# A change to a kernel

A Trainium2 kernel in Tile for eight cores. Each change is traced through the code before it is run; then its result is given, and at the end why.

## The inputs

From the reference program:

~~~python
D_MODEL = 1024
BATCH = 1
SEQ = 256
DEPTH = 1
SB_HEAD_DIM = 64
SB_WIDTH = D_MODEL
SB_HEADS = SB_WIDTH // SB_HEAD_DIM
QUERY_BLOCK = 128
ML_HEADS = 4
ML_WIDTH = D_MODEL
ML_HEAD_DIM = ML_WIDTH // ML_HEADS
ML_CHUNK = 64
CONV_WIDTH = 4
N_EXPERTS = 32
TOP_K = 4
D_FF = D_MODEL
SWIGLU_LIMIT = 7.0
SWIGLU_ALPHA = 1.702
MOE_BLOCK = 128
N_MOD = 6
EPS = 1e-6
IN_SPLIT = (SB_WIDTH, SB_WIDTH, SB_WIDTH, 2 * ML_WIDTH, ML_WIDTH, ML_WIDTH, ML_HEADS, ML_HEADS, D_MODEL, D_MODEL)
N_IN = 3 * SB_WIDTH + 4 * ML_WIDTH + 2 * ML_HEADS + 2 * D_MODEL
kernel_name = "hybrid_stickbreak_mlstm_moe_adaln"
_drawn_inputs = setup_float32
def setup_float32(seed: int = 0) -> dict:
    key = jax.random.key(0)
    ks = jax.random.split(key, 24)
    f32 = jnp.float32
    nrm = lambda k, shape, s: jax.random.normal(k, shape, f32) * s
    return {
        "x": nrm(ks[0], (BATCH, SEQ, D_MODEL), 1.0),
        "c": nrm(ks[1], (BATCH, D_MODEL), 1.0),
        "ada_w": nrm(ks[2], (DEPTH, D_MODEL, N_MOD * D_MODEL), 0.2 * D_MODEL ** -0.5),
        "ada_b": nrm(ks[3], (DEPTH, N_MOD * D_MODEL), 0.02),
        "norm1_g": 1.0 + nrm(ks[4], (DEPTH, D_MODEL), 0.02),
        "w_in": nrm(ks[5], (DEPTH, D_MODEL, N_IN), D_MODEL ** -0.5),
        "conv_w": nrm(ks[6], (DEPTH, CONV_WIDTH, 2 * ML_WIDTH), CONV_WIDTH ** -0.5),
        "conv_b": nrm(ks[7], (DEPTH, 2 * ML_WIDTH), 0.02),
        "ml_b_i": nrm(ks[8], (DEPTH, ML_HEADS), 0.1),
        "ml_b_f": jnp.broadcast_to(jnp.linspace(3.0, 6.0, ML_HEADS, dtype=f32), (DEPTH, ML_HEADS))
                   + nrm(ks[9], (DEPTH, ML_HEADS), 0.1),
        "ml_norm_g": 1.0 + nrm(ks[10], (DEPTH, ML_WIDTH), 0.02),
        "w_branch_a": nrm(ks[11], (DEPTH, SB_WIDTH, D_MODEL), SB_WIDTH ** -0.5),
        "w_branch_b": nrm(ks[12], (DEPTH, ML_WIDTH, D_MODEL), ML_WIDTH ** -0.5),
        "w_out": nrm(ks[13], (DEPTH, D_MODEL, D_MODEL), D_MODEL ** -0.5),
        "norm2_g": 1.0 + nrm(ks[14], (DEPTH, D_MODEL), 0.02),
        "router_w": nrm(ks[15], (DEPTH, D_MODEL, N_EXPERTS), D_MODEL ** -0.5),
        "router_b": nrm(ks[16], (DEPTH, N_EXPERTS), 0.01),
        "expert_w1": nrm(ks[17], (DEPTH, N_EXPERTS, D_MODEL, 2 * D_FF), D_MODEL ** -0.5),
        "expert_b1": nrm(ks[18], (DEPTH, N_EXPERTS, 2 * D_FF), 0.01),
        "expert_w2": nrm(ks[19], (DEPTH, N_EXPERTS, D_FF, D_MODEL), D_FF ** -0.5),
        "expert_b2": nrm(ks[20], (DEPTH, N_EXPERTS, D_MODEL), 0.01),
        "final_g": 1.0 + nrm(ks[21], (D_MODEL,), 0.02),
    }
def setup_float32(seed=0):
    import zlib
    import numpy as np
    out = dict(_drawn_inputs(seed))
    spreads = {}
    factors = {'ada_b': 3.565,
     'norm1_g': 8.0,
     'conv_w': 3.561,
     'conv_b': 200.0,
     'ml_b_i': 200.0,
     'ml_b_f': 3.798,
     'ml_norm_g': 8.0,
     'norm2_g': 8.0,
     'router_b': 8.0,
     'expert_b1': 31.096,
     'expert_b2': 64.0,
     'final_g': 20.906}
    for name, (base, spread) in spreads.items():
        noise = np.random.default_rng([zlib.crc32(name.encode()), seed]).standard_normal(out[name].shape)
        drawn = base * np.exp(spread * noise) if base else spread * noise
        out[name] = jnp.asarray(drawn.astype(out[name].dtype))
    for name, factor in factors.items():
        out[name] = (out[name] * factor).astype(out[name].dtype)
    return out
def setup_inputs():
    return {k: jnp.asarray(v).astype(jnp.bfloat16) for k, v in setup_float32(0).items()}
~~~

## The kernel

This version passes the check below. Parts that the changes do not touch are left out, as marked.

~~~python
from concourse import mybir
import concourse.bass as bass
BF = mybir.dt.bfloat16
F = mybir.dt.float32
ALU = mybir.AluOpType
ACTF = mybir.ActivationFunctionType
# ... lines 7 to 13 stand in the diff
        "ada_w": (None, None, ax),
        "expert_w1": (None, ax, None, None),
# ... lines 16 to 33 stand in the diff
    psp = tc.psum_pool(name="ps", bufs=8)
    with sbp as sb, ringp as ring, wkp as wk, psp as ps:
        nps = [0]
        def bank(name, dt=F, n=512, parts=128):
            return ps.tile([parts, n], dt, name=name, tag="bank")
        def t(name, shape, dt=F, tag=None):
            return sb.tile(shape, dt, name=name, tag=tag or name)
        def slot(name, shape, dt=BF):
            return ring.tile(shape, dt, name=name, tag="ring")
        x2v = ins["x"][0]
        xt = t("xt", [128, 2, 1024], BF, "s1")
# ... lines 45 to 51 stand in the diff
            w = slot(f"adaw{j}", [128, 4, 768])
            S.dma_start(out=w[:], in_=ins["ada_w"][0, j * 512:(j + 1) * 512].rearrange("(k p) f -> p k f", p=128))
            adaw.append(w)
        S.dma_start(out=rows[48:56, :], in_=ins["norm1_g"][0, :].rearrange("(k p) -> k p", p=128))
        S.dma_start(out=rows[56:64, :], in_=ins["norm2_g"][0, :].rearrange("(k p) -> k p", p=128))
        for j in range(2):
# ... lines 58 to 99 stand in the diff
        S.dma_start(out=rb[:], in_=ins["router_b"][0:1, :])
        xo = t("xo", [128, 256], BF)
# ... lines 102 to 130 stand in the diff
            eng.memset(z[:], val)
            return z
        def asel(out, in_, pattern, op, fill, base, cm):
            P.affine_select(out=out, in_=in_, pattern=pattern, compare_op=op, fill=fill, base=base, channel_multiplier=cm)
        onesb = memset(V, "onesb", [128, 128], BF, 1.0)
        onesf = memset(V, "onesf", [128, 256], F, 1.0)
        identb = t("identb", [128, 128], BF)
        asel(identb[:], onesb[:], [[-1, 128]], ALU.is_equal, 0.0, 0, 1)
        identf = t("identf", [128, 128], F)
        V.tensor_copy(identf[:], identb[:])
        negone = memset(V, "negone", [128, 128], F, -1.0)
        ntri = t("ntri", [128, 128], F)
        asel(ntri[:], negone[:], [[-1, 128]], ALU.is_ge, 0.0, 0, 1)
        zer = memset(V, "zer", [128, 128], BF, 0.0)
        negm = t("negm", [128, 128], BF)
        asel(negm[:], zer[:], [[1, 128]], ALU.is_gt, -1e30, 0, -1)
        incm = t("incm", [128, 128], F)
        asel(incm[:], onesf[:, 0:128], [[1, 128]], ALU.is_ge, 0.0, 0, -1)
        strl = t("strl", [128, 128], BF)
        asel(strl[:], onesb[:], [[1, 128]], ALU.is_gt, 0.0, 0, -1)
        bones = memset(V, "bones", [128, 32, 4], F, 1.0 / 1024)
        asel(bones[:], bones[:], [[-4, 32], [0, 4]], ALU.is_ge, 0.0, 0, 1)
        asel(bones[:], bones[:], [[4, 32], [0, 4]], ALU.is_ge, 0.0, 3, -1)
        sel8 = t("sel8", [8, 2, 32, 4], F)
        V.memset(sel8[:], 1.0)
        asel(sel8[:], sel8[:], [[-1, 2], [0, 32], [-2, 4]], ALU.is_equal, 0.0, 0, 1)
# ... lines 157 to 176 stand in the diff
        V.tensor_scalar(sc[:], thc[:], 0.5, 0.5, op0=ALU.mult, op1=ALU.add)
        V.tensor_tensor(sc[:], sc[:], cc, op=ALU.mult)
        chl = t("chl", [128, 8, 2], BF)
        V.tensor_copy(chl[:, :, 0], sc[:])
        V.tensor_tensor(chl[:, :, 1], sc[:], chl[:, :, 0], op=ALU.subtract)
        mps = bank("mps")
# ... lines 183 to 186 left out
        V.tensor_reduce(mymod[:], mps[:, 0:12].rearrange("p (j h) -> p j h", h=2), axis=mybir.AxisListType.X, op=ALU.add)
        modg = t("modg", [128, 8, 6])
        with tc.collective(replica_groups=G8, shared_outs=[modg[:]], sems=1) as co:
            (r,) = co.sems
            inc = co.remote_dma_broadcast_einops(modg[:], mymod[:], remote_sem=r, repeat="R p f -> S p R f")
# ... lines 192 to 198 stand in the diff
        rst = t("rst", [128, 2])
        P.tensor_tensor(rst[:], ms[:], nhalf[:, 0:2], op=ALU.pow)
        rbp = bank("rbp")
        for b in range(2):
            dg = wk.tile([128, 128], F, name="dg")
            V.tensor_scalar(dg[:], identf[:], rst[:, b:b + 1], None, op0=ALU.mult)
            T.matmul(rbp[:, b * 128:(b + 1) * 128], onesf[:, 0:128], dg[:], start=True, stop=True)
        rbs = t("rbs", [128, 256])
        A.copy(rbs[:], rbp[:, 0:256])
        for k4 in range(2):
            xp = bank("xp", BF, 1024)
            for k in range(4):
                for b in range(2):
                    T.transpose(xp[:, k * 256 + b * 128:k * 256 + b * 128 + 128], xt[:, b, (k4 * 4 + k) * 128:(k4 * 4 + k + 1) * 128], identb[:])
            V.tensor_tensor(xnT[:, k4 * 4:k4 * 4 + 4, :], xp[:].rearrange("p (k t) -> p k t", k=4), rbs[:].unsqueeze(1).broadcast_to([128, 4, 256]), op=ALU.mult)
        mod = t("mod", [128, 48])
        V.tensor_tensor(mod[:], modg[:].rearrange("p r f -> p (r f)"), cols[:, 0:48], op=ALU.add)
        A1 = t("A1", [128, 8])
        V.scalar_tensor_tensor(A1[:], mod[:, 8:16], 1.0, cols[:, 48:56], op0=ALU.add, op1=ALU.mult)
        hh = t("hh", [128, 8, 256], BF, "s3")
        hl = t("hl", [128, 8, 256], BF, "s2")
# ... lines 220 to 383 stand in the diff
        mrow = t("mrow", [8, 256])
        V.tensor_scalar(mrow[:, 0:128], mrp[0:8, 0:128], 0.5, None, op0=ALU.mult)
        V.tensor_copy(mrow[:, 128:256], mrp[0:8, 128:256])
        for j in range(2):
# ... lines 388 to 394 stand in the diff
        T.matmul(gqp[:, 256:512], sel4[:].rearrange("k a b -> k (a b)"), fgr[:], start=True, stop=True)
        gq = t("gq", [128, 512])
# ... lines 397 to 405 stand in the diff
        V.tensor_tensor(rwh[:, :, 32:64], rwf[:], rwh[:, :, 0:32], op=ALU.subtract)
        rbf = t("rbf", [1, 32])
        rbps = bank("rbps")
# ... lines 409 to 444 stand in the diff
            T.matmul(sp_[:, 0:1], bones[:].rearrange("p a b -> p (a b)"), s1[:], start=True, stop=True)
            me = t(name + "m", [128, 1])
            V.tensor_scalar(me[:], sp_[:, 0:1], EPS, None, op0=ALU.add)
            rr = t(name + "r", [128, 1])
            P.tensor_tensor(rr[:], me[:], nhalf[:, 0:1], op=ALU.pow)
            return rr
        rr = rms_scale(x2[:], "n2")
        x2n = t("x2n", [128, 256], BF)
        V.tensor_scalar(x2n[:], x2[:], rr[:], None, op0=ALU.mult)
        X2 = t("X2", [128, 2, 1024], BF, "s2")
        Wall = t("Wall", [128, 2, 32])
        with tc.collective(replica_groups=G8, shared_outs=[X2[:]], sems=1, stream="x2") as co:
            (r,) = co.sems
            inc = co.remote_dma_broadcast_einops(X2[:], x2n[:], remote_sem=r, repeat="R (u b q) f -> S (R u) b (q f)", sizes=dict(b=2, q=4, u=16))
            co.wait_inc(r, inc, acquire=[X2[:]])
# ... lines 460 to 485 left out
        with tc.collective(replica_groups=G8, shared_outs=[Wall[:]], sems=1, stream="x2") as co:
            (r,) = co.sems
            inc = co.remote_dma_broadcast_einops(Wall[:], Wt[:], remote_sem=r, repeat="R (u b) e -> S (R u) b e", sizes=dict(b=2, u=16))
            co.wait_inc(r, inc, acquire=[Wall[:]])
# ... lines 490 to 498 left out
        V.scalar_tensor_tensor(pm[:, 0], mk_[:, 0], -1000.0, pp[:, 0:4], op0=ALU.mult, op1=ALU.add)
        V.scalar_tensor_tensor(pm[:, 1], mk_[:, 1], -1000.0, pp[:, 0:4], op0=ALU.mult, op1=ALU.add)
        V.tensor_tensor(pm[:, 1], pm[:, 1], mk_[:, 0], op=ALU.add)
        Sm = t("Sm", [128, 2, 4, CAP], BF)
        for b in range(2):
            V.tensor_tensor(Sm[:, b], iot[:].unsqueeze(1).broadcast_to([128, 4, CAP]), pm[:, b].unsqueeze(2).broadcast_to([128, 4, CAP]), op=ALU.is_equal)
        hg = t("hg", [128, 8, 4 * CAP], BF, "s3")
        for k in range(8):
            g_ = bank("g_")
            for b in range(2):
                T.matmul(g_[:, 0:4 * CAP], X2[:, b, k * 128:(k + 1) * 128], Sm[:, b].rearrange("p e n -> p (e n)"), start=(b == 0), stop=(b == 1))
            if k % 2:
                A.activation(hg[:, k, :], g_[:, 0:4 * CAP], ACTF.Identity, scale=A2[:, k:k + 1], bias=mod[:, 24 + k:25 + k])
            else:
# ... lines 513 to 523 stand in the diff
                T.transpose(sp2[:, e * 128:(e + 1) * 128], SW[:, b, e].rearrange("p d n -> p (d n)"), identb[:])
            V.tensor_copy(SWT[:, b].rearrange("p e t -> p (e t)"), sp2[:, 0:512])
        wtp = bank("wtp")
        for b in range(2):
            T.transpose(wtp[0:4, b * 128:(b + 1) * 128], Wo[:, b, :], identf[:])
# ... lines 529 to 532 left out
        acc = [[bank(f"acc{b}{j}") for j in range(2)] for b in range(2)]
        for b in range(2):
            for j in range(2):
                T.matmul(acc[b][j][:], WT4[:, b, :], b2[:, j * 512:(j + 1) * 512], start=True, stop=False, skip_group_check=True)
        for e in range(4):
            act = wk.tile([128, 8, CAP], BF, name="act")
            xe = hg[:, :, e * CAP:(e + 1) * CAP]
            for c in range(4):
                w = w1c[e, c]
                gl = bank("gl")
                for g in range(2):
                    for j in range(2):
                        dst = gl[:, (g * 2 + j) * CAP:(g * 2 + j + 1) * CAP]
# ... lines 546 to 557 left out
            yt = bank("yt")
            for k in range(8):
                for j in range(2):
                    T.matmul(yt[j * 64:j * 64 + CAP, :], act[:, k, :], w2c[e, k // 4][:, k % 4, j * 512:(j + 1) * 512], start=(k == 0), stop=(k == 7), skip_group_check=True)
            ys = wk.tile([128, 512], BF, name="ys")
            A.copy(ys[:], yt[:])
            for b in range(2):
                for j in range(2):
                    T.matmul(acc[b][j][:], SWT[j * 64:j * 64 + CAP, b, e, :], ys[j * 64:j * 64 + CAP, :], start=False, stop=(e == 3), skip_group_check=True)
        ymo = t("ymo", [128, 2, 1024], BF, "s1")
        for b in range(2):
            for j in range(2):
                if j:
# ... lines 571 to 585 stand in the diff
            co.wait_inc(r, inc, acquire=[fall[:]])
        S.dma_start(out=outs[0][0].flatten().rearrange("(r p f) -> p r f", r=8, p=128), in_=fall[:])
~~~

## The check

Each version is built for the chip and then run in the instruction-level simulator with its race detector on. The run must end, and the outputs must be finite and agree with the reference within bounds. A version can fail by a data race, a semaphore race, a deadlock, NaN or inf, wrong values, a read of memory that it has not written, or a refusal by the build. The simulator fills memory that was never written with NaN and refuses most reads of bytes that still belong to an earlier tile. Tile gives a tile its slot at its first write; tiles of one tag take their slots in the order in which the code first writes them, while other ready work may be reordered; a deadlock over slots is found when the kernel is built.

## Change 1, to the kernel above

~~~diff
--- before.py
+++ after.py
@@ -7,7 +7,8 @@
 G8 = [list(range(8))]
 EPS = 1e-6
 CAP = 64
-NRING = 12
+DEPTH = 3
+NRING = 14
 def input_shard_spec():
     ax = ("core_a", "core_b", "hbm")
     return {
@@ -16,18 +17,17 @@
         "expert_w2": (None, ax, None, None),
         "expert_b1": (None, ax, None),
         "expert_b2": (None, ax, None),
-        "w_out": (None, ax, None),
-        "w_branch_a": (None, None, ax),
-        "w_branch_b": (None, None, ax),
-        "ml_norm_g": (None, ax),
+        "w_out": (None, ("core_a", "core_b"), None),
+        "ml_norm_g": (None, ("core_a", "core_b")),
     }
 def kernel(tc, ins, outs):
     nc = tc.nc
     V, A, P, T, S = nc.vector, nc.scalar, nc.gpsimd, nc.tensor, nc.sync
-    pid = S.partition_id()
-    pidv = V.partition_id()
+    pida = nc.partition_id()
+    pid = pida
     hd = pid // 2
-    hv = pidv // 2
+    up = pid % 2
+    hv, pidv = hd, pid
     sbp = tc.sbuf_pool(name="sb", bufs=1)
     ringp = tc.sbuf_pool(name="ring", bufs=NRING)
     wkp = tc.sbuf_pool(name="wk", bufs=2)
@@ -45,7 +45,7 @@
         S.dma_start(out=xt[:], in_=x2v.rearrange("(b p) d -> p b d", p=128))
         rows = t("rows", [96, 128], BF)
         P.memset(rows[:], 0.0)
-        S.dma_start(out=rows[85:93, :], in_=ins["c"][0, :].rearrange("(k p) -> k p", p=128))
+        S.dma_start(out=rows[86:94, :], in_=ins["c"][0, :].rearrange("(k p) -> k p", p=128))
         S.dma_start(out=rows[0:48, :], in_=ins["ada_b"][0, :].rearrange("(k p) -> k p", p=128))
         adaw = []
         for j in range(2):
@@ -58,42 +58,40 @@
             S.dma_start(out=rows[64 + 8 * j:72 + 8 * j, :], in_=ins["conv_w"][0, :, bass.ds(hd * 256 + j * 1024, 256)].rearrange("t (c p) -> t c p", p=128))
         for j in range(2):
             S.dma_start(out=rows[80 + 2 * j:82 + 2 * j, :], in_=ins["conv_b"][0, bass.ds(hd * 256 + j * 1024, 256)].rearrange("(c p) -> c p", p=128))
-        S.dma_start(out=rows[84:85, :], in_=ins["ml_norm_g"][0:1, :])
+        S.dma_start(out=rows[84:86, :], in_=ins["ml_norm_g"][0, :].rearrange("(k p) -> k p", p=128))
         win = ins["w_in"][0].rearrange("(k p) f -> p k f", p=128)
+        SYNC = mybir.DependencyInfo(mybir.DependencyClass.Sync, mybir.DependencyReason.DATA)
+        dmas = []
+        def big(dst, src):
+            d = S.dma_start(out=dst, in_=src)
+            if len(dmas) >= DEPTH:
+                tc.add_manual_dep(d.ins, dmas[-DEPTH].ins.name, SYNC, reason="throttle")
+            dmas.append(d)
+            return d
         xnT = slot("xnT", [128, 8, 256], F)
-        po = pid * 128
-        WA = slot("WA", [128, 8, 512])
-        WB = slot("WB", [128, 8, 512])
-        WC = slot("WC", [128, 8, 512])
+        WQ = slot("WQ", [128, 8, 512])
+        WV = slot("WV", [128, 8, 512])
+        WX = slot("WX", [128, 8, 512])
         WD = slot("WD", [128, 4096])
-        wq, wkk, wo = WA[:, :, 0:128], WA[:, :, 128:256], WA[:, :, 384:512]
-        wmq, wmk = WB[:, :, 0:256], WB[:, :, 256:512]
-        wga, wgb = WC[:, :, 256:384], WC[:, :, 384:512]
-        wvs, wvm = WA[:, :, 256:384], WC[:, :, 0:256]
-        wba = WD[:, 0:1024].rearrange("p (k f) -> p k f", k=8)
-        wbb = WD[:, 1024:2048].rearrange("p (k f) -> p k f", k=8)
-        wout, wo2 = WD[:, 2048:3072], WD[:, 3072:4096]
         yall = slot("yall", [128, 8, 2, 256])
-        def wload(dst, off, n):
-            S.dma_start(out=dst, in_=win[:, :, bass.ds(off, n)])
-        wload(wq, po, 128)
-        wload(wkk, po + 1024, 128)
+        wq, wkk = WQ[:, :, 0:256], WQ[:, :, 256:512]
+        wv, wg = WV[:, :, 0:256], WV[:, :, 256:512]
+        wx, wo = WX[:, :, 0:256], WX[:, :, 256:512]
+        wout, wo2 = WD[:, 0:2048].rearrange("p (c f) -> p c f", c=2), WD[:, 2048:4096].rearrange("p (c f) -> p c f", c=2)
+        def wload(dst, off):
+            for j in range(2):
+                big(dst[:, 4 * j:4 * j + 4, :], win[:, 4 * j:4 * j + 4, bass.ds(off, 256)])
+        u3 = hd * 256 + up * 3072
+        wload(wq, u3)
+        wload(wkk, u3 + 1024)
         wif = t("wif", [128, 8, 8], BF)
-        wload(wif[:], 7168, 8)
+        S.dma_start(out=wif[:], in_=win[:, :, 7168:7176])
         bif = t("bif", [33, 4], BF)
         S.dma_start(out=bif[0:1, :], in_=ins["ml_b_i"][0:1, :])
         S.dma_start(out=bif[32:33, :], in_=ins["ml_b_f"][0:1, :])
-        wload(wvs, po + 2048, 128)
-        wload(wmq, hd * 256 + 3072, 256)
-        wload(wmk, hd * 256 + 4096, 256)
-        wload(wvm[:, :, 0:128], po + 5120, 128)
-        wload(wvm[:, :, 128:256], hd * 512 + 5248 - po, 128)
-        wload(wo, po + 6144, 128)
-        wload(wga, po + 7176, 128)
-        wload(wgb, po + 8200, 128)
-        S.dma_start(out=wba, in_=ins["w_branch_a"][0].rearrange("(k p) f -> p k f", p=128))
-        S.dma_start(out=wbb, in_=ins["w_branch_b"][0].rearrange("(k p) f -> p k f", p=128))
-        S.dma_start(out=wout, in_=ins["w_out"][0])
+        wload(wv, u3 + 2048)
+        wload(wg, hd * 256 + up * 1024 + 7176)
+        big(wout, ins["w_out"][0].rearrange("(c p) f -> p c f", p=128))
         rw = t("rw", [128, 8, 32], BF)
         S.dma_start(out=rw[:], in_=ins["router_w"][0].rearrange("(k p) e -> p k e", p=128))
         rb = t("rb", [1, 32], BF)
@@ -102,29 +100,22 @@
         S.dma_start(out=xo[:], in_=x2v[bass.ds(pid * 32, 32), :].rearrange("t (q f) -> (t q) f", q=4))
         fgr = t("fgr", [4, 256], BF)
         S.dma_start(out=fgr[:], in_=ins["final_g"][:].rearrange("(q f) -> q f", q=4))
-        b1 = t("b1", [4, 2048], BF)
-        S.dma_start(out=b1[:], in_=ins["expert_b1"][0])
+        b1 = t("b1", [128, 2048], BF)
+        P.memset(b1[:], 0.0)
+        S.dma_start(out=b1[0:4, :], in_=ins["expert_b1"][0])
         b2 = t("b2", [4, 1024], BF)
-        last_small = S.dma_start(out=b2[:], in_=ins["expert_b2"][0])
-        w1c, w2c, dmas = {}, {}, []
-        SYNC = mybir.DependencyInfo(mybir.DependencyClass.Sync, mybir.DependencyReason.DATA)
-        def chunk(dst, src):
-            d = S.dma_start(out=dst, in_=src)
-            if len(dmas) >= 4:
-                tc.add_manual_dep(d.ins, dmas[-4].ins.name, SYNC, reason="throttle")
-            else:
-                tc.add_manual_dep(d.ins, last_small.ins.name, SYNC, reason="throttle")
-            dmas.append(d)
+        S.dma_start(out=b2[:], in_=ins["expert_b2"][0])
+        w1c, w2c = {}, {}
         def load_expert(e):
             for c in range(4):
                 w = ring.tile([128, 8, 2, 256], BF, name=f"w1_{e}_{c}", tag="ring")
                 for g in range(2):
-                    chunk(w[:, :, g, :], ins["expert_w1"][0, e].rearrange("(k p) (g c f) -> g c p k f", p=128, g=2, c=4)[g, c])
+                    big(w[:, :, g, :], ins["expert_w1"][0, e].rearrange("(k p) (g c f) -> g c p k f", p=128, g=2, c=4)[g, c])
                 w1c[e, c] = w
             for c in range(2):
                 w = ring.tile([128, 4, 1024], BF, name=f"w2_{e}_{c}", tag="ring")
                 for g in range(2):
-                    chunk(w[:, 2 * g:2 * g + 2, :], ins["expert_w2"][0, e].rearrange("(c k p) f -> c p k f", p=128, c=4)[2 * c + g])
+                    big(w[:, 2 * g:2 * g + 2, :], ins["expert_w2"][0, e].rearrange("(c k p) f -> c p k f", p=128, c=4)[2 * c + g])
                 w2c[e, c] = w
         def memset(eng, name, shape, dt, val):
             z = t(name, shape, dt)
@@ -157,20 +148,20 @@
         sel4 = t("sel4", [4, 32, 4], BF)
         V.memset(sel4[:], 1.0)
         asel(sel4[:], sel4[:], [[0, 32], [-1, 4]], ALU.is_equal, 0.0, 0, 1)
-        selr = t("selr", [8, 8, 128], F)
+        selr = t("selr", [8, 8, 128], F, "s5")
         V.memset(selr[:], 1.0)
         asel(selr[:], selr[:], [[-1, 8], [0, 128]], ALU.is_equal, 0.0, 0, 1)
-        e4 = t("e4", [4, 4, CAP], BF)
+        e4 = t("e4", [128, 4, CAP], BF)
         V.memset(e4[:], 1.0)
         asel(e4[:], e4[:], [[-1, 4], [0, CAP]], ALU.is_equal, 0.0, 0, 1)
         iot = t("iot", [128, CAP], F)
         P.iota(iot[:], pattern=[[1, CAP]], base=-1000, channel_multiplier=0, allow_small_or_imprecise_dtypes=True)
-        nhalf = memset(V, "nhalf", [128, 256], F, -0.5)
+        nhalf = memset(V, "nhalf", [128, 2], F, -0.5)
         cps = bank("cps", BF, 1024)
         T.transpose(cps[:, 0:96], rows[:], identb[0:96, 0:96])
         cols = t("cols", [128, 96])
         V.tensor_copy(cols[:], cps[:, 0:96])
-        cc = cols[:, 85:93]
+        cc = cols[:, 86:94]
         thc = t("thc", [128, 8])
         A.activation(thc[:], cc, ACTF.Tanh, scale=0.5)
         sc = t("sc", [128, 8])
@@ -192,7 +183,7 @@
             co.wait_inc(r, inc, acquire=[modg[:]])
         ssq = t("ssq", [128, 2])
         for b in range(2):
-            sq = wk.tile([128, 1024], BF, name="sq")
+            sq = t(f"sq{b}", [128, 1024], BF, f"g{b}")
             A.activation(sq[:], xt[:, b, :], ACTF.Square, accum_out=ssq[:, b:b + 1])
         ms = t("ms", [128, 2])
         V.tensor_scalar(ms[:], ssq[:], 1.0 / 1024, EPS, op0=ALU.mult, op1=ALU.add)
@@ -220,164 +211,188 @@
         for k in range(8):
             A.activation(hh[:, k, :], xnT[:, k, :], ACTF.Identity, scale=A1[:, k:k + 1], bias=mod[:, k:k + 1])
             h3 = wk.tile([128, 256], F, name="h3")
-            P.tensor_scalar(h3[:], xnT[:, k, :], A1[:, k:k + 1], mod[:, k:k + 1], op0=ALU.mult, op1=ALU.add)
-            V.tensor_tensor(hl[:, k, :], h3[:], hh[:, k, :], op=ALU.subtract)
-        def projT(dst, w, lo=False):
+            V.scalar_tensor_tensor(h3[:], xnT[:, k, :], A1[:, k:k + 1], hh[:, k, :], op0=ALU.mult, op1=ALU.subtract)
+            (P if k % 2 else V).tensor_scalar(hl[:, k, :], h3[:], mod[:, k:k + 1], None, op0=ALU.add)
+        def projT(dst, w, c, lo=False):
             n = 16 if lo else 8
             for i in range(n):
                 k = i // 2 if lo else i
                 hx = hl if (lo and i % 2) else hh
-                T.matmul(dst, w[:, k, :], hx[:, k, :], start=(i == 0), stop=(i == n - 1))
-        qk = bank("qk")
-        projT(qk[:, 0:256], wq, True)
-        projT(qk[:, 256:512], wkk, True)
-        q3 = t("q3", [128, 256])
-        k3 = t("k3", [128, 256])
-        A.mul(q3[:], qk[:, 0:256], 0.125)
-        V.tensor_copy(k3[:], qk[:, 256:512])
-        wsel = memset(V, "wsel", [128, 8, 33], BF, 0.0)
-        V.tensor_copy(wsel[:, :, 0:1], wif[:, :, bass.ds(hv, 1)])
-        V.tensor_copy(wsel[:, :, 32:33], wif[:, :, bass.ds(hv + 4, 1)])
-        gps = bank("gps")
-        for k in range(8):
-            T.matmul(gps[0:33, 0:256], wsel[:, k, :], hh[:, k, :], start=(k == 0), stop=(k == 7))
-        zt = []
-        for hx in range(2):
-            z = bank(f"z{hx}")
-            sl = slice(hx * 64, hx * 64 + 64)
-            T.matmul(z[:, 0:256], k3[sl, 0:128], q3[sl, 0:256], start=True, stop=False, skip_group_check=True)
-            T.matmul(z[:, 256:384], k3[sl, 128:256], q3[sl, 128:256], start=False, stop=False, skip_group_check=True)
-            zt.append(z)
-        for hx in range(2):
-            z = zt[hx]
-            T.matmul(z[:, 0:128], identb[:], negm[:], start=False, stop=False, skip_group_check=True)
-            T.matmul(z[:, 256:384], identb[:], negm[:], start=False, stop=False, skip_group_check=True)
-        spz = t("spz", [128, 2, 384])
-        for hx in range(2):
-            A.activation(spz[:, hx, :], zt[hx][:, 0:384], ACTF.Softplus)
-        bff = t("bff", [33, 2])
-        V.tensor_scalar(bff[32:33, 0:1], bif[32:33, bass.ds(hv, 1)], -1.0, None, op0=ALU.mult)
-        V.tensor_copy(bff[0:1, 0:1], bif[0:1, bass.ds(hv, 1)])
-        spf = t("spf", [1, 256])
-        A.activation(spf[:], gps[32:33, 0:256], ACTF.Softplus, scale=-1.0, bias=bff[32:33, 0:1])
-        for hx in range(2):
-            z = zt[hx]
-            T.matmul(z[:, 0:256], ntri[:], spz[:, hx, 0:256], start=False, stop=False, skip_group_check=True)
-            T.matmul(z[:, 128:256], negone[:], spz[:, hx, 256:384], start=False, stop=False, skip_group_check=True)
-            T.matmul(z[:, 256:384], ntri[:], spz[:, hx, 256:384], start=False, stop=True, skip_group_check=True)
-        aT = t("aT", [128, 2, 384], BF)
-        for hx in range(2):
-            A.activation(aT[:, hx, :], zt[hx][:, 0:384], ACTF.Exp)
-        vps = bank("vps")
-        for b in range(2):
+                T.matmul(dst, w[:, k, c * 128:(c + 1) * 128], hx[:, k, :], start=(i == 0), stop=(i == n - 1))
+        def projV(dst):
+            for b in range(2):
+                for k in range(8):
+                    T.matmul(dst[:, b * 256:(b + 1) * 256], hh[:, k, b * 128:(b + 1) * 128], wv[:, k, :], start=(k == 0), stop=(k == 7))
+        yab = t("yab", [128, 2, 256], BF)
+        vsb = t("vsb", [128, 2, 256], BF)
+        wdiag = t("wdiag", [128, 20, 128], BF, "s6")
+        for i in range(20):
+            P.tensor_scalar(wdiag[:, i, :], identb[:], cols[:, 64 + i:65 + i], None, op0=ALU.mult)
+        def attention():
+            A.dma_start(out=wx, in_=ins["w_branch_a"][0, :, bass.ds(hd * 256, 256)].rearrange("(k p) f -> p k f", p=128))
+            vps = bank("vps")
+            for c in range(2):
+                qk = bank(f"qk{c}")
+                projT(qk[:, 0:256], wq, c, True)
+                projT(qk[:, 256:512], wkk, c, True)
+                q3 = t(f"q3{c}", [128, 256], F, f"zb{c}")
+                k3 = t(f"k3{c}", [128, 256], F, f"d{c}")
+                A.mul(q3[:], qk[:, 0:256], 0.125)
+                V.tensor_copy(k3[:], qk[:, 256:512])
+                if c == 0:
+                    projV(vps)
+                    V.tensor_copy(vsb[:].rearrange("p b f -> p (b f)"), vps[:])
+                yp = bank(f"yp{c}")
+                for hx in range(2):
+                    z = bank(f"z{c}{hx}")
+                    sl = slice(hx * 64, hx * 64 + 64)
+                    T.matmul(z[:, 0:256], k3[sl, 0:128], q3[sl, 0:256], start=True, stop=False, skip_group_check=True)
+                    T.matmul(z[:, 256:384], k3[sl, 128:256], q3[sl, 128:256], start=False, stop=False, skip_group_check=True)
+                    T.matmul(z[:, 0:128], identb[:], negm[:], start=False, stop=False, skip_group_check=True)
+                    T.matmul(z[:, 256:384], identb[:], negm[:], start=False, stop=False, skip_group_check=True)
+                    spz = t(f"spz{c}{hx}", [128, 384], F, f"g{2 * c + hx}")
+                    A.activation(spz[:], z[:, 0:384], ACTF.Softplus)
+                    T.matmul(z[:, 0:256], ntri[:], spz[:, 0:256], start=False, stop=False, skip_group_check=True)
+                    T.matmul(z[:, 128:256], negone[:], spz[:, 256:384], start=False, stop=False, skip_group_check=True)
+                    T.matmul(z[:, 256:384], ntri[:], spz[:, 256:384], start=False, stop=True, skip_group_check=True)
+                    zs.append((c, hx, z, yp))
+            for c, hx, z, yp in zs:
+                aT = t(f"aT{c}{hx}", [128, 384], BF, f"a{2 * c + hx}")
+                A.activation(aT[:], z[:, 0:384], ACTF.Exp)
+                sl = slice(hx * 64, hx * 64 + 64)
+                vs = slice(c * 128 + hx * 64, c * 128 + hx * 64 + 64)
+                T.matmul(yp[sl, 0:256], vsb[:, 0, vs], aT[:, 0:256], start=True, stop=False, skip_group_check=True)
+                T.matmul(yp[sl, 128:256], vsb[:, 1, vs], aT[:, 256:384], start=False, stop=True, skip_group_check=True)
+                if hx:
+                    V.tensor_copy(yab[:, c, :], yp[:, 0:256])
+        zs = []
+        def mlstm():
+            A.dma_start(out=wo, in_=win[:, :, bass.ds(hd * 256 + 6144, 256)])
+            A.dma_start(out=wx, in_=ins["w_branch_b"][0, :, bass.ds(hd * 256, 256)].rearrange("(k p) f -> p k f", p=128))
+            wsel = memset(V, "wsel", [128, 8, 33], BF, 0.0)
+            V.tensor_copy(wsel[:, :, 0:1], wif[:, :, bass.ds(hv, 1)])
+            V.tensor_copy(wsel[:, :, 32:33], wif[:, :, bass.ds(hv + 4, 1)])
+            gps = bank("gps")
             for k in range(8):
-                T.matmul(vps[:, b * 128:(b + 1) * 128], hh[:, k, b * 128:(b + 1) * 128], wvs[:, k, :], start=(k == 0), stop=(k == 7))
-        vsb = t("vsb", [128, 2, 128], BF)
-        V.tensor_copy(vsb[:].rearrange("p b f -> p (b f)"), vps[:, 0:256])
-        yp = bank("yp")
-        for hx in range(2):
-            sl = slice(hx * 64, hx * 64 + 64)
-            T.matmul(yp[sl, 0:256], vsb[:, 0, sl], aT[:, hx, 0:256], start=True, stop=False, skip_group_check=True)
-            T.matmul(yp[sl, 128:256], vsb[:, 1, sl], aT[:, hx, 256:384], start=False, stop=True, skip_group_check=True)
-        yab = t("yab", [128, 2, 256], BF)
-        V.tensor_copy(yab[:, 0, :], yp[:, 0:256])
-        nB = t("nB", [1, 256])
-        V.tensor_tensor_scan(nB[:], onesf[0:1, :], spf[:], 0.0, op0=ALU.mult, op1=ALU.add)
-        gr = t("gr", [1, 256])
-        V.scalar_tensor_tensor(gr[:], gps[0:1, 0:256], bff[0:1, 0:1], nB[:], op0=ALU.add, op1=ALU.add)
-        r2 = t("r2", [1, 512])
-        V.tensor_tensor_scan(r2[:, 0:256], gr[:], gr[:], 0.0, op0=ALU.max, op1=ALU.max)
-        em = t("em", [1, 256])
-        V.tensor_tensor(em[:], nB[:], r2[:, 0:256], op=ALU.subtract)
-        V.tensor_scalar(em[:], em[:], 43.0, None, op0=ALU.min)
-        A.activation(r2[:, 256:512], em[:], ACTF.Exp)
-        gcp = bank("gcp")
-        for b in range(2):
-            T.matmul(gcp[:, b:b + 1], gr[0:1, b * 128:(b + 1) * 128], onesf[0:1, 0:1], start=True, stop=True)
-        gc = t("gc", [128, 2])
-        V.tensor_copy(gc[:], gcp[:, 0:2])
-        bcp = bank("bcp")
-        T.matmul(bcp[:], onesf[0:1, 0:128], r2[:], start=True, stop=True)
-        emt = t("emt", [128, 256])
-        A.copy(emt[:], bcp[:, 256:512])
-        dd = t("dd", [128, 384])
-        V.tensor_scalar(dd[:, 0:256], bcp[:, 0:256], gc[:, 0:1], 0.0, op0=ALU.subtract, op1=ALU.max)
-        V.tensor_scalar(dd[:, 256:384], bcp[:, 128:256], gc[:, 1:2], 0.0, op0=ALU.subtract, op1=ALU.max)
-        Wd = t("Wd", [128, 384])
-        A.activation(Wd[:], dd[:], ACTF.Exp, scale=-1.0)
-        P.tensor_tensor(Wd[:, 0:128], Wd[:, 0:128], incm[:], op=ALU.mult)
-        P.tensor_tensor(Wd[:, 256:384], Wd[:, 256:384], incm[:], op=ALU.mult)
-        def conv(w, cw, cb, dst):
-            cp = bank("cp")
+                T.matmul(gps[0:33, 0:256], wsel[:, k, :], hh[:, k, :], start=(k == 0), stop=(k == 7))
+            bff = t("bff", [33, 2])
+            V.tensor_scalar(bff[32:33, 0:1], bif[32:33, bass.ds(hv, 1)], -1.0, None, op0=ALU.mult)
+            V.tensor_copy(bff[0:1, 0:1], bif[0:1, bass.ds(hv, 1)])
+            spf = t("spf", [1, 256])
+            A.activation(spf[:], gps[32:33, 0:256], ACTF.Softplus, scale=-1.0, bias=bff[32:33, 0:1])
+            nB = t("nB", [1, 256])
+            V.tensor_tensor_scan(nB[:], onesf[0:1, :], spf[:], 0.0, op0=ALU.mult, op1=ALU.add)
+            gr = t("gr", [1, 256])
+            V.scalar_tensor_tensor(gr[:], gps[0:1, 0:256], bff[0:1, 0:1], nB[:], op0=ALU.add, op1=ALU.add)
+            mr_ = t("mr_", [1, 256])
+            V.tensor_tensor_scan(mr_[:], gr[:], gr[:], 0.0, op0=ALU.max, op1=ALU.max)
+            em = t("em", [1, 256])
+            V.tensor_tensor(em[:], nB[:], mr_[:], op=ALU.subtract)
+            V.tensor_scalar(em[:], em[:], 43.0, None, op0=ALU.min)
+            bcp = bank("bcp")
+            T.matmul(bcp[:, 0:256], onesf[0:1, 0:128], mr_[:], start=True, stop=True)
+            gcp = bank("gcp")
+            for b in range(2):
+                T.matmul(gcp[:, b:b + 1], gr[0:1, b * 128:(b + 1) * 128], onesf[0:1, 0:1], start=True, stop=True)
+                T.matmul(gcp[:, 2 + b:3 + b], em[0:1, b * 128:(b + 1) * 128], onesf[0:1, 0:1], start=True, stop=True)
+            gc = t("gc", [128, 4])
+            V.tensor_copy(gc[:], gcp[:, 0:4])
+            emt = t("emt", [128, 2])
+            A.activation(emt[:], gc[:, 2:4], ACTF.Exp)
+            dd = t("dd", [128, 384], F, "g1")
+            V.tensor_scalar(dd[:, 0:256], bcp[:, 0:256], gc[:, 0:1], 0.0, op0=ALU.subtract, op1=ALU.max)
+            V.tensor_scalar(dd[:, 256:384], bcp[:, 128:256], gc[:, 1:2], 0.0, op0=ALU.subtract, op1=ALU.max)
+            Wd = t("Wd", [128, 384], F, "g2")
+            A.activation(Wd[:], dd[:], ACTF.Exp, scale=-1.0)
+            P.tensor_tensor(Wd[:, 0:128], Wd[:, 0:128], incm[:], op=ALU.mult)
+            P.tensor_tensor(Wd[:, 256:384], Wd[:, 256:384], incm[:], op=ALU.mult)
+            qks = []
+            for n_, (w, c0) in enumerate(((wq, 0), (wkk, 8))):
+                cp = bank(f"cp{n_}")
+                for c in range(2):
+                    projT(cp[:, c * 256:(c + 1) * 256], w, c)
+                cs = t(f"cs{n_}", [128, 2, 256], BF, f"a{n_}")
+                if n_:
+                    V.tensor_copy(cs[:].rearrange("p c t -> p (c t)"), cp[:])
+                else:
+                    A.copy(cs[:].rearrange("p c t -> p (c t)"), cp[:])
+                dst = t(f"mqk{n_}", [128, 2, 256], BF, f"a{2 + n_}")
+                cv = bank(f"cv{n_}")
+                for c in range(2):
+                    o = cv[:, c * 256:(c + 1) * 256]
+                    T.matmul(o, wdiag[:, c0 + 6 + c, :], cs[:, c, :], start=(c == 0), stop=False, skip_group_check=True)
+                    T.matmul(o, wdiag[:, 16 + 2 * n_ + c, :], onesb2[:], start=False, stop=False, skip_group_check=True)
+                    for tap in (2, 1, 0):
+                        d = 3 - tap
+                        T.matmul(o[:, d:256], wdiag[:, c0 + 2 * tap + c, :], cs[:, c, 0:256 - d], start=False, stop=(tap == 0 and c == 1), skip_group_check=True)
+                th = t(f"th{n_}", [128, 512], F, f"g{3 if n_ else 0}")
+                A.activation(th[:], cv[:], ACTF.Tanh, scale=0.5)
+                V.scalar_tensor_tensor(dst[:].rearrange("p c t -> p (c t)"), th[:], 1.0, cv[:], op0=ALU.add, op1=ALU.mult)
+                qks.append(dst)
+            mq, mk = qks
+            vps = bank("vps2")
+            projV(vps)
+            A.copy(vsb[:].rearrange("p b f -> p (b f)"), vps[:])
+            sps = bank("sps")
             for c in range(2):
-                for k in range(8):
-                    T.matmul(cp[:, c * 256:(c + 1) * 256], w[:, k, c * 128:(c + 1) * 128], hh[:, k, :], start=(k == 0), stop=(k == 7))
+                T.matmul(sps[:, 0:256], mk[:, c, 0:128], mq[:, c, :], start=(c == 0), stop=False, skip_group_check=True)
             for c in range(2):
-                src = cp[:, c * 256:(c + 1) * 256]
-                ac = wk.tile([128, 256], F, name="ac")
-                A.activation(ac[:], src, ACTF.Identity, scale=cols[:, cw + 6 + c:cw + 7 + c], bias=cols[:, cb + c:cb + c + 1])
-                for tap in (2, 1, 0):
-                    d = 3 - tap
-                    V.scalar_tensor_tensor(ac[:, d:256], src[:, 0:256 - d], cols[:, cw + 2 * tap + c:cw + 2 * tap + c + 1], ac[:, d:256], op0=ALU.mult, op1=ALU.add)
-                th = wk.tile([128, 256], F, name="thq")
-                A.activation(th[:], ac[:], ACTF.Tanh, scale=0.5)
-                V.scalar_tensor_tensor(dst[:, c, :], th[:], 1.0, ac[:], op0=ALU.add, op1=ALU.mult)
-        mq = t("mq", [128, 2, 256], BF)
-        mk = t("mk", [128, 2, 256], BF)
-        conv(wmq, 64, 80, mq)
-        conv(wmk, 72, 82, mk)
-        vml = t("vml", [128, 2, 256], BF)
-        vp2 = bank("vp2")
-        for b in range(2):
-            for k in range(8):
-                T.matmul(vp2[:, b * 256:(b + 1) * 256], hh[:, k, b * 128:(b + 1) * 128], wvm[:, k, :], start=(k == 0), stop=(k == 7))
-        A.copy(vml[:].rearrange("p b f -> p (b f)"), vp2[:])
-        tho = t("tho", [128, 256])
-        thg = t("thg", [128, 2, 256])
-        op_ = bank("op_")
-        projT(op_[:, 0:256], wo)
-        A.activation(tho[:], op_[:, 0:256], ACTF.Tanh, scale=0.5)
-        sps = bank("sps")
-        for c in range(2):
-            T.matmul(sps[:, 0:256], mk[:, c, 0:128], mq[:, c, :], start=(c == 0), stop=False, skip_group_check=True)
-        for c in range(2):
-            T.matmul(sps[:, 256:384], mk[:, c, 128:256], mq[:, c, 128:256], start=False, stop=(c == 1), skip_group_check=True)
-        ST = t("ST", [128, 384], BF)
-        V.scalar_tensor_tensor(ST[:], sps[:, 0:384], 1.0 / 64, Wd[:], op0=ALU.mult, op1=ALU.mult)
-        nps_ = bank("nps_")
-        dps = bank("dps")
-        T.matmul(dps[:, 0:256], onesb[:], ST[:, 0:256], start=True, stop=False, skip_group_check=True)
-        T.matmul(dps[:, 128:256], onesb[:], ST[:, 256:384], start=False, stop=True, skip_group_check=True)
-        for c in range(2):
-            T.matmul(nps_[:, c * 256:c * 256 + 256], vml[:, 0, c * 128:(c + 1) * 128], ST[:, 0:256], start=(c == 0), stop=False, skip_group_check=True)
-            T.matmul(nps_[:, c * 256 + 128:c * 256 + 256], vml[:, 1, c * 128:(c + 1) * 128], ST[:, 256:384], start=False, stop=(c == 1), skip_group_check=True)
-        nsq = t("nsq", [128, 512], BF)
-        A.activation(nsq[:], nps_[:], ACTF.Square)
+                T.matmul(sps[:, 256:384], mk[:, c, 128:256], mq[:, c, 128:256], start=False, stop=(c == 1), skip_group_check=True)
+            ST = t("ST", [128, 384], BF, "zb0")
+            V.scalar_tensor_tensor(ST[:], sps[:, 0:384], 1.0 / 64, Wd[:], op0=ALU.mult, op1=ALU.mult)
+            num = bank("num")
+            dps = bank("dps")
+            for c in range(2):
+                T.matmul(num[:, c * 256:c * 256 + 256], vsb[:, 0, c * 128:(c + 1) * 128], ST[:, 0:256], start=(c == 0), stop=False, skip_group_check=True)
+                T.matmul(num[:, c * 256 + 128:c * 256 + 256], vsb[:, 1, c * 128:(c + 1) * 128], ST[:, 256:384], start=False, stop=(c == 1), skip_group_check=True)
+            T.matmul(dps[:, 0:1], ST[:, 0:128], onesb[:, 0:1], start=True, stop=False, skip_group_check=True)
+            T.matmul(dps[:, 1:2], ST[:, 128:256], onesb[:, 0:1], start=False, stop=False, skip_group_check=True)
+            T.matmul(dps[:, 1:2], ST[:, 256:384], onesb[:, 0:1], start=False, stop=False, skip_group_check=True)
+            nsq = t("nsq", [128, 512], BF, "zb1")
+            A.activation(nsq[:], num[:], ACTF.Square)
+            for b in range(2):
+                for c in range(2):
+                    T.matmul(dps[:, 2 + b:3 + b], nsq[:, c * 256 + b * 128:c * 256 + b * 128 + 128], onesq[:, 0:1], start=False, stop=(b == 1 and c == 1), skip_group_check=True)
+            op_ = bank("op_")
+            for c in range(2):
+                projT(op_[:, c * 256:(c + 1) * 256], wo, c)
+            tho = t("tho", [128, 512], F, "g0")
+            A.activation(tho[:], op_[:], ACTF.Tanh, scale=0.5)
+            dab = t("dab", [128, 2])
+            A.activation(dab[:], dps[:, 0:2], ACTF.Abs)
+            V.tensor_tensor(dab[:], dab[:], emt[:], op=ALU.max)
+            dsq = t("dsq", [128, 2])
+            V.scalar_tensor_tensor(dsq[:], dab[:], EPS, dab[:], op0=ALU.mult, op1=ALU.mult)
+            V.tensor_tensor(dsq[:], dps[:, 2:4], dsq[:], op=ALU.add)
+            rh = t("rh", [128, 2])
+            P.tensor_tensor(rh[:], dsq[:], nhalf[:], op=ALU.pow)
+            rhb = bank("rhb")
+            for b in range(2):
+                dg = wk.tile([128, 128], F, name="dg")
+                V.tensor_scalar(dg[:], identf[:], rh[:, b:b + 1], None, op0=ALU.mult)
+                T.matmul(rhb[:, b * 128:(b + 1) * 128], onesf[:, 0:128], dg[:], start=True, stop=True)
+            ngh = t("ngh", [128, 2])
+            V.tensor_scalar(ngh[:], cols[:, 84:86], 0.5, None, op0=ALU.mult)
+            rhs_ = t("rhs_", [128, 256], F, "d0")
+            A.copy(rhs_[:], rhb[:, 0:256])
+            V.scalar_tensor_tensor(tho[:], tho[:], 1.0, num[:], op0=ALU.add, op1=ALU.mult)
+            for c in range(2):
+                V.scalar_tensor_tensor(yab[:, c, :], tho[:, c * 256:(c + 1) * 256], ngh[:, c:c + 1], rhs_[:], op0=ALU.mult, op1=ALU.mult)
         onesq = memset(V, "onesq", [128, 128], BF, 1.0 / 256)
-        ssp = bank("ssp")
-        for c in range(2):
-            T.matmul(ssp[:, 0:256], onesq[:], nsq[:, c * 256:(c + 1) * 256], start=(c == 0), stop=(c == 1))
-        dab = t("dab", [128, 256])
-        A.activation(dab[:], dps[:, 0:256], ACTF.Abs)
-        V.tensor_tensor(dab[:], dab[:], emt[:], op=ALU.max)
-        dsq = t("dsq", [128, 256])
-        V.scalar_tensor_tensor(dsq[:], dab[:], EPS, dab[:], op0=ALU.mult, op1=ALU.mult)
-        V.tensor_tensor(dsq[:], ssp[:, 0:256], dsq[:], op=ALU.add)
-        rh = t("rh", [128, 256])
-        P.tensor_tensor(rh[:], dsq[:], nhalf[:], op=ALU.pow)
-        ngh = t("ngh", [128, 1])
-        V.tensor_scalar(ngh[:], cols[:, 84:85], 0.5, None, op0=ALU.mult)
-        u1 = t("u1", [128, 256])
-        V.scalar_tensor_tensor(u1[:], nps_[:, 0:256], ngh[:], rh[:], op0=ALU.mult, op1=ALU.mult)
-        V.scalar_tensor_tensor(yab[:, 1, :], tho[:], 1.0, u1[:], op0=ALU.add, op1=ALU.mult)
+        onesb2 = memset(V, "onesb2", [128, 256], BF, 1.0)
+        with tc.If(up < 1) as cmp:
+            attention()
+        with cmp.Else():
+            mlstm()
         with tc.collective(replica_groups=G8, shared_outs=[yall[:]], sems=1) as co:
             (r,) = co.sems
             inc = co.remote_dma_broadcast_einops(yall[:], yab[:], remote_sem=r, repeat="R p c f -> S p R c f")
             co.wait_inc(r, inc, acquire=[yall[:]])
         gp = bank("gp")
-        projT(gp[:, 0:256], wga)
-        projT(gp[:, 256:512], wgb)
-        A.activation(thg[:].rearrange("p a b -> p (a b)"), gp[:], ACTF.Tanh, scale=0.5)
+        for c in range(2):
+            projT(gp[:, c * 256:(c + 1) * 256], wg, c)
+        thg = t("thg", [128, 512], F, "g2")
+        A.activation(thg[:], gp[:], ACTF.Tanh, scale=0.5)
         mrp = bank("mrp")
         T.transpose(mrp[0:8, 0:128], mod[:, 16:24], identf[:])
         T.transpose(mrp[0:8, 128:256], mod[:, 40:48], identf[:])
@@ -388,7 +403,7 @@
             gb_ = bank("gb_")
             for k in range(4):
                 T.matmul(gb_[:, k * 128:(k + 1) * 128], selr[:, j * 4 + k, :], mrow[:, 0:128], start=True, stop=True)
-            V.tensor_tensor(wo2[:, j * 512:(j + 1) * 512], gb_[:], wout[:, j * 512:(j + 1) * 512], op=ALU.mult)
+            V.tensor_tensor(wo2[:, :, j * 512:(j + 1) * 512], wout[:, :, j * 512:(j + 1) * 512], gb_[:].unsqueeze(1).broadcast_to([128, 2, 512]), op=ALU.mult)
         gqp = bank("gqp")
         for j in range(2):
             T.matmul(gqp[:, j * 128:(j + 1) * 128], sel8[:, j].rearrange("k a b -> k (a b)"), mrow[:, 128:256], start=True, stop=True)
@@ -397,9 +412,9 @@
         A.copy(gq[:], gqp[:])
         A2 = t("A2", [128, 8])
         V.scalar_tensor_tensor(A2[:], mod[:, 32:40], 1.0, cols[:, 56:64], op0=ALU.add, op1=ALU.mult)
-        rwf = t("rwf", [128, 8, 32])
-        rwh = t("rwh", [128, 8, 64], BF)
-        rw3 = t("rw3", [128, 8, 32])
+        rwf = t("rwf", [128, 8, 32], F, "a1")
+        rwh = t("rwh", [128, 8, 64], BF, "a2")
+        rw3 = t("rw3", [128, 8, 32], F, "a0")
         V.tensor_copy(rw3[:], rw[:])
         V.tensor_tensor(rwf[:], rw3[:], A2[:].unsqueeze(2).broadcast_to([128, 8, 32]), op=ALU.mult)
         V.tensor_copy(rwh[:, :, 0:32], rwf[:])
@@ -409,36 +424,43 @@
         for k in range(8):
             T.matmul(rbps[0:1, 0:32], mod[:, 24 + k:25 + k], rw3[:, k, :], start=(k == 0), stop=(k == 7))
         V.tensor_tensor(rbf[:], rbps[0:1, 0:32], rb[:], op=ALU.add)
+        ysel = t("ysel", [128, 4, 512], BF, "s5")
+        yav = yall[:].rearrange("p (h u) c t -> p h u (c t)", u=2)
+        for i in range(2):
+            V.tensor_copy(ysel[:, 2 * i:2 * i + 2, :], yav[:, 2 * i:2 * i + 2, bass.ds(up, 1), :].rearrange("p h u t -> p (h u) t"))
         mp = bank("mp")
-        for c, w in ((0, wba), (1, wbb)):
+        for c in range(2):
             for k in range(8):
-                T.matmul(mp[:, c * 256:(c + 1) * 256], w[:, k, :], yall[:, k, c, :], start=(k == 0), stop=(k == 7))
-        m2 = t("m2", [128, 2, 256])
+                T.matmul(mp[:, c * 256:(c + 1) * 256], wx[:, k, c * 128:(c + 1) * 128], ysel[:, k // 2, (k % 2) * 256:(k % 2 + 1) * 256], start=(k == 0), stop=(k == 7))
+        mT = t("mT", [128, 2, 256], BF)
         for c in range(2):
-            V.scalar_tensor_tensor(m2[:, c, :], thg[:, c, :], 1.0, mp[:, c * 256:(c + 1) * 256], op0=ALU.add, op1=ALU.mult)
-        mT = t("mT", [128, 256], BF)
-        V.tensor_tensor(mT[:], m2[:, 0, :], m2[:, 1, :], op=ALU.add)
+            V.scalar_tensor_tensor(mT[:, c, :], thg[:, c * 256:(c + 1) * 256], 1.0, mp[:, c * 256:(c + 1) * 256], op0=ALU.add, op1=ALU.mult)
         ymix = t("ymix", [128, 2, 1024], BF, "s1")
-        mTv = mT[:].rearrange("p (t b) -> p b t", b=2)
+        mTv = mT[:].rearrange("p c (t b) -> p c b t", b=2)
         for b in range(2):
             for j in range(2):
                 o_ = bank("o_")
-                T.matmul(o_[:], mTv[:, b, :], wo2[:, j * 512:(j + 1) * 512], start=True, stop=True)
+                for c in range(2):
+                    T.matmul(o_[:], mTv[:, c, b, :], wo2[:, c, j * 512:(j + 1) * 512], start=(c == 0), stop=(c == 1))
                 if j:
                     A.copy(ymix[:, b, 512:1024], o_[:])
                 else:
                     V.tensor_copy(ymix[:, b, 0:512], o_[:])
-        def rscatter(dst, src):
-            with tc.collective(replica_groups=G8, shared_outs=[dst[:]], shared_ins=[src[:]], sems=1) as co:
+        def a2a_sum(name, src):
+            ra = t(name, [128, 8, 256], BF, "s4")
+            with tc.collective(replica_groups=G8, shared_outs=[ra[:]], sems=1) as co:
                 (r,) = co.sems
-                inc = co.remote_dma_broadcast_einops(dst[:], src[:], remote_sem=r, reduce="R (S u) b (q f) -> S (u b q) f", op=ALU.add, sizes=dict(b=2, q=4, f=256))
-                co.wait_inc(r, inc, acquire=[dst[:]], acquire_for_writing=[src[:]])
-        xr = t("xr", [128, 256], BF)
-        rscatter(xr, ymix)
+                inc = co.remote_dma_broadcast_einops(ra[:], src[:], remote_sem=r, rearrange="R (S u) b (q f) -> S (u b q) R f", sizes=dict(b=2, q=4, f=256))
+                co.wait_inc(r, inc, acquire=[ra[:]])
+            sm = bank("sm")
+            for k in range(8):
+                T.matmul(sm[:, 0:256], identb[:], ra[:, k, :], start=(k == 0), stop=(k == 7))
+            return sm
+        xr = a2a_sum("ra1", ymix)
         x2 = t("x2", [128, 256])
-        V.tensor_tensor(x2[:], xr[:], xo[:], op=ALU.add)
+        V.tensor_tensor(x2[:], xr[:, 0:256], xo[:], op=ALU.add)
         def rms_scale(xx, name):
-            sqs = wk.tile([128, 256], F, name="sqs")
+            sqs = t(name + "q", [128, 256], F, "d1")
             s1 = t(name + "s", [128, 1])
             V.tensor_tensor_reduce(sqs[:], xx, xx, 1.0, 0.0, ALU.mult, ALU.add, s1[:])
             sp_ = bank("sp_")
@@ -513,11 +535,11 @@
                 V.tensor_scalar(hg[:, k, :], g_[:, 0:4 * CAP], A2[:, k:k + 1], mod[:, 24 + k:25 + k], op0=ALU.mult, op1=ALU.add)
         Wh = t("Wh", [128, 2, 4])
         V.tensor_scalar(Wh[:], Wo[:], 0.5, None, op0=ALU.mult)
-        SW = t("SW", [128, 2, 4, 2, CAP], BF)
+        SW = t("SW", [128, 2, 4, 2, CAP], BF, "g0")
         for b in range(2):
             for d in range(2):
                 V.tensor_tensor(SW[:, b, :, d, :], Sm[:, b], Wh[:, b].unsqueeze(2).broadcast_to([128, 4, CAP]), op=ALU.mult)
-        SWT = t("SWT", [128, 2, 4, 128], BF)
+        SWT = t("SWT", [128, 2, 4, 128], BF, "g1")
         for b in range(2):
             sp2 = bank("sp2", BF, 1024)
             for e in range(4):
@@ -571,15 +593,14 @@
                     A.copy(ymo[:, b, 512:1024], acc[b][j][:])
                 else:
                     V.tensor_copy(ymo[:, b, 0:512], acc[b][j][:])
-        mr = t("mr", [128, 256], BF)
-        rscatter(mr, ymo)
-        x3 = t("x3", [128, 256])
-        V.tensor_tensor(x3[:], mr[:], gq[:, 0:256], op=ALU.mult)
+        mr = a2a_sum("ra2", ymo)
+        x3 = t("x3", [128, 256], F, "zb0")
+        V.tensor_tensor(x3[:], mr[:, 0:256], gq[:, 0:256], op=ALU.mult)
         V.tensor_tensor(x3[:], x3[:], x2[:], op=ALU.add)
         r3 = rms_scale(x3[:], "n3")
         fo = t("fo", [128, 256], BF)
         V.scalar_tensor_tensor(fo[:], x3[:], r3[:], gq[:, 256:512], op0=ALU.mult, op1=ALU.mult)
-        fall = t("fall", [128, 8, 256], BF)
+        fall = t("fall", [128, 8, 256], BF, "s6")
         with tc.collective(replica_groups=G8, shared_outs=[fall[:]], sems=1) as co:
             (r,) = co.sems
             inc = co.remote_dma_broadcast_einops(fall[:], fo[:], remote_sem=r, repeat="R p f -> S p R f")
~~~

### Trace

1. The diff, in order.
   - Constants: `NRING` 12 to 14, `DEPTH = 3`. The shard specs of `w_out` and `ml_norm_g` become four-way; the branch weights lose theirs.
   - Ids come from `nc.partition_id()`, with a new `up = pid % 2`.
   - `rows`: `ml_norm_g` takes 84:86, `c` takes 86:94.
   - Ring tiles become `WQ`, `WV`, `WX`, `WD`; `big` throttles loads.
   - `b1` and `e4` grow to 128 partitions. `nhalf` shrinks to 2 columns.
   - `sq`, `selr` and others move to shared tags.
   - `hl` is computed in another order.
   - Attention and mLSTM go under `tc.If(up < 1)` / `Else`. The conv becomes diagonal matmuls.
   - `wo2` becomes [128,2,1024] and `ysel` is new. Output mixing runs over two row blocks.
   - `rscatter` becomes `a2a_sum`. `SW`, `SWT`, `x3` and `fall` get tags.

2. Sharding and offsets. With order (core_a, core_b, hbm), `hd = pid // 2` matches a four-way split, as the earlier use of `hd` with `conv_w` implies. `w_out` gives 256 rows, read as `"(c p) f -> p c f"`, c=2. Core 5 has hd=2, up=1, so `u3 = 512+3072`: mLSTM q, then +1024 gives k (4096+512) and +2048 gives v (5120+512). `wg` is at 512+1024+7176 = 8712, the second gate. Core 0 reads 0, 1024, 2048 and 7176. The `IN_SPLIT` sums agree.

3. `rows`/`cols`. 48 + 8 + 8 + 16 + 4 + 2 + 8 ends at 94 of 96, with no overlap. `P.memset(rows[:], 0.0)` fills 94:96. `cc = cols[:, 86:94]` follows the move, and so does `cols[:, 84:86]` in `ngh`.

4. Ring slots. Sizes: `xnT` is 8·256·4 = 8192 B; each weight tile, `yall` and each expert tile is also 8192 B. Could the late first write of `WX` (inside the If) deadlock behind expert tiles? Eight tiles precede the experts (`adaw0`, `adaw1`, `xnT`, four weights, `yall`), and 14 slots hold all eight. The calls of `load_expert` are in lines left out. No printed line before the If calls it, and lines 183 to 186 hold the `mps` work and presumably the creation of `mymod`. The printed lines show no cycle. In `big` the fourth load waits on the first, the ninth (`wout`) on the sixth: the edges point only backwards.

5. Space. The ring takes 114688 B. The visible `sb` tags come to roughly 75 KB (s1 to s6 25.6 KB, g 8 KB, a/zb/d 8 KB, `b1` and `b2` 6 KB, constants, [1,256] rows) and the visible `wk` tiles to about 7 KB. That is near 197 KB against 212992 B, which the Trainium skill's SBUF page gives as about 208 KiB usable. The remaining ~15 KB must cover tiles in left-out lines; an exact total cannot be formed.

6. Shared tags with bufs=1. g0 carries `sq0`, `spz00`, `th0`, `tho`, `SW`. `th0` is last read by the `dst` product, before `tho`. g2 carries `spz10`, `Wd`, `thg`; `Wd` ends at `ST`. a0 to a3: `cs0` ends at the conv matmuls before `rw3`; `mqk1` ends at `sps`. zb0: `q30` ends before the last scores, and `ST` ends at `dps`. s5: `selr`'s last read is the `gb_` loop, ahead of `ysel`. No tag needs its old tile after its next tile's first write.

7. The branches and what survives them. `yab` and `vsb` are written in both. `wx` is loaded in both by `A.dma_start`. `wo` is loaded only in `mlstm`, which alone reads it. `zs`, `onesq` and `onesb2` are defined after the function bodies but before the calls, so the closures resolve. Both collectives around the branch stay outside it, so every core takes part.

8. PSUM in `attention`. First writes: qk0, vps, z00, z01, qk1, z10, z11, yp0, yp1. That is nine, with qk0 released after `q30`/`k30` and vps after `vsb`, so at most eight are needed. In a z bank, `start=True` on 0:256 clears the whole bank's bits, so `z[:, 256:384]` with `start=False` overwrites. Later matmuls add. `yp` opens one group per 64-partition half: different quadrants, so one start does not clear the other's bits. `vs = c*128 + hx*64` picks the right head.

9. PSUM in `mlstm`. `cv`: only c=0's first matmul has `start=True`; columns 256:512 start with clear bits, and the full-width tap 3 overwrites before the bias and shifted taps add. Diagonals: tap 3 of q is `wdiag[6+c]` = cols 70+c, tap 0 is 64+c, k's are 72 onward, the bias is 80+2n+c. All match `rows`. `dps`: column 0 starts the bank; columns 1, 2, 3 each overwrite once and then add. Column 1 sums the key blocks 0 and 1 for queries 128:256, and columns 2 and 3 sum two feature blocks with 1/256. The Trainium skill's PSUM page gives this idiom: start only on the first matmul in the bank, with disjoint columns.

10. mLSTM algebra. `em` is moved to token columns by K=1 matmuls into `gcp[:, 2:4]`; `emt = exp` of [128,2] matches `dab`. Could the four `start=True` matmuls of `gcp` destroy each other? They clear bits, not data, and nothing accumulates. `rhb` through `dg` gives rh[token] on all partitions. (1+tanh(x/2))x doubles q and k, so 1/64 leaves 1/16 = 1/sqrt(256). `ngh` supplies the 0.5 of the output gate. `cs` adds one bf16 rounding, which is small.

11. Operand legality. Each V op has at most one PSUM tensor: `cv`, `sps`, `num`, `dps[:, 2:4]`, `gb_`, `xr`. Pool ops (`wdiag`, `hl`, `rh`, `Wd`) touch SBUF only. `rh` uses `nhalf[:]` [128,2], and the remaining users slice 0:2 and 0:1. `h3 = xn*A1 - hh` then `+ mod` is the same residual with fp32 rounding.

12. Mixing. `yall` index R = 2h+u; `ysel[:, h, c*256+t]` takes u=up. For k=5: h=2, c=1, feature 640+p, which is `wx[:, 5]`. Each core adds its branch's 256 columns times 256 rows of `w_out`; eight partial products sum to both branches. `mTv` keeps token = 2t+b.

13. `a2a_sum`. Source partition (S u), b, (q f) goes to `S (u b q) R f`: 16·2·4 = 128 partitions, R=8, f=256. `xo` has the same (t q) order. The identity matmuls sum eight bf16 terms in fp32, first start and last stop. Does dropping `acquire_for_writing=[src[:]]` let `ymo` overwrite `ymix` while it is being sent? `ymo` depends on the complete `X2`, each part of which needs that core's complete `ra1`, including this core's send. The s1 reuse is therefore ordered by data. `ra2` in s4 follows the same arrival chain, and `shared_outs` declares its buffer.

14. `b1` and `e4`. Rows 4:128 of `b1` are zeroed before the DMA into 0:4, and the select leaves `e4` zero there, so a 128-row product equals the old 4-row one. Their readers are in lines left out; both operands grew together.

15. Weighing. No printed line fails. The riskiest new accesses are data that crosses the If and the reuse of s1 without the acquire. The first closes on both branches writing `yab` and `wx`, the second on the `X2` `co.wait_inc` chain. Residual doubt lies in space, the builder's handling of the size-1 `(h u)` view, and the unseen expert loads. The forecast is a pass.

Verdict before the run: it passes the check (chance of passing: 77 in 100).

### Result

The version passed the check.

## Why change 1 passed

A near version deadlocked:

~~~text
concourse.bass_interp.DeadlockException: Deadlock detected!
Tile X2_870 (needed by I-873, InstRemoteDMABroadcastHostgenTriggerAnt from kernel.py::477) is waiting for a slot of tag 's2' of pool 'sb' (bufs=1); all of that tag's slots are held by hl_317.
Tile q31_498 (needed by I-377, BassTileConditionalBlock from kernel.py::382) is waiting for a slot of tag 'b1' of pool 'sb' (bufs=1); all of that tag's slots are held by b1_158.
If the tiles on a line above must be live at the same time, raise bufs= for their tag or give some of them another tag.
[cut]
~~~

From that version to this one:

~~~diff
--- before.py
+++ after.py
@@ -236,5 +236,5 @@
                 projT(qk[:, 0:256], wq, c, True)
                 projT(qk[:, 256:512], wkk, c, True)
-                q3 = t(f"q3{c}", [128, 256], F, f"b{c}")
+                q3 = t(f"q3{c}", [128, 256], F, f"zb{c}")
                 k3 = t(f"k3{c}", [128, 256], F, f"d{c}")
                 A.mul(q3[:], qk[:, 0:256], 0.125)
@@ -339,5 +339,5 @@
             for c in range(2):
                 T.matmul(sps[:, 256:384], mk[:, c, 128:256], mq[:, c, 128:256], start=False, stop=(c == 1), skip_group_check=True)
-            ST = t("ST", [128, 384], BF, "b0")
+            ST = t("ST", [128, 384], BF, "zb0")
             V.scalar_tensor_tensor(ST[:], sps[:, 0:384], 1.0 / 64, Wd[:], op0=ALU.mult, op1=ALU.mult)
             num = bank("num")
@@ -349,5 +349,5 @@
             T.matmul(dps[:, 1:2], ST[:, 128:256], onesb[:, 0:1], start=False, stop=False, skip_group_check=True)
             T.matmul(dps[:, 1:2], ST[:, 256:384], onesb[:, 0:1], start=False, stop=False, skip_group_check=True)
-            nsq = t("nsq", [128, 512], BF, "b1")
+            nsq = t("nsq", [128, 512], BF, "zb1")
             A.activation(nsq[:], num[:], ACTF.Square)
             for b in range(2):
@@ -360,5 +360,6 @@
             A.activation(tho[:], op_[:], ACTF.Tanh, scale=0.5)
             dab = t("dab", [128, 2])
-            V.tensor_tensor(dab[:], dps[:, 0:2], emt[:], op=ALU.abs_max)
+            A.activation(dab[:], dps[:, 0:2], ACTF.Abs)
+            V.tensor_tensor(dab[:], dab[:], emt[:], op=ALU.max)
             dsq = t("dsq", [128, 2])
             V.scalar_tensor_tensor(dsq[:], dab[:], EPS, dab[:], op0=ALU.mult, op1=ALU.mult)
@@ -594,5 +595,5 @@
                     V.tensor_copy(ymo[:, b, 0:512], acc[b][j][:])
         mr = a2a_sum("ra2", ymo)
-        x3 = t("x3", [128, 256], F, "b0")
+        x3 = t("x3", [128, 256], F, "zb0")
         V.tensor_tensor(x3[:], mr[:, 0:256], gq[:, 0:256], op=ALU.mult)
         V.tensor_tensor(x3[:], x3[:], x2[:], op=ALU.add)
~~~

The rule rests on the near version's message and on the helper `t`: tiles of one tag share its `bufs` slots, and a tag defaults to the tile's name in `tag=tag or name`. Pool `sb` has `bufs=1`.

The easiest place to break was the tag of `q3`. With `f"b{c}"`, c=1 gives tag 'b1', which is also the default tag of `b1 = t("b1", [128, 2048], BF)`, the expert bias. `b1` is written early by `P.memset(b1[:], 0.0)` and its DMA, and the message shows it still holding the slot when the block needs one; its readers are in lines left out, and as the expert bias it is taken to be read in the expert phase. So `q31` would wait for a slot that only the expert phase frees, while the expert phase needs the result of the conditional block that holds `q31`. The message names this: q31_498, needed by BassTileConditionalBlock, waits on tag 'b1', held by b1_158. The X2_870 line, held by hl_317, is likely downstream, since `hl` is read inside that block.

In this version `f"zb{c}"`, "zb0" and "zb1" match no printed tile name, and the tiles sharing them follow one another: `q30`, `ST`, `x3`; `q31`, `nsq`. Each earlier tile's last reader comes before the next tile's need. The near version's `nsq` had the same collision in the other arm. Its `abs_max` line also differs, but the message does not mention it.

On a chip. No chip run of this version is shown, and a pass in the simulator leaves that open.

The trace in hindsight. The forecast was right. Step 6 decides it: it checks shared tags, though of the two renamed tags it follows only zb0, and it never compares tags with default names, so the `b1` clash is not raised. Step 8's "at most eight are needed" holds: it lists `yp0` and `yp1` after the z banks, as the code first writes them, and by then `qk0` and `vps` have had their last readers. Step 13's premise that "this core's send" is covered is sound: each receiver's `ra1` needs all eight pushes.

Steps 4, 5 and 14 rested on left-out lines: expert load calls, the space total, readers of `b1` and `e4`. The pass settles slot order, space, the `(h u)` view and the s1 reuse in the simulator.

To carry over. When a change gives tiles explicit shared tags in a `bufs=1` pool, compare every generated tag, with its loop values filled in, against the default tags that other tiles take from their names, and check that the holder is released before the newcomer is needed.
